# Gated hybrid block: bidirectional state-space scan, convolution branch and output projection

A Trainium2 kernel in Tile, and a series of changes to it. Each change is traced through the code, then its result is given.

The kernel normalises 512 token rows and 256 context rows, transposes them on TensorE, modulates them, and projects them with weight blocks that stream through `wall` in the order of `ORDER`. Each projection weight is split into a high and a low F32R part, so a projection other than `dt` sums three products per 128-row block in PSUM. A loop over eight groups runs the short convolution, the two-directional state scan and its gating, and later loops finish the convolution branch and the output projections, with DRAM tiles holding intermediates. The PSUM pool `pp` has the tags `px`, `m`, `pc`, `yd` and `yo`, and Tile makes every read wait for its writer and every reused slot wait for its earlier accessors. `chain` and `follow` add edges that fix only the scheduling order of chosen instructions, such as the opening TensorE sequence.

## The inputs

The reference program's inputs, by name, type and shape:

~~~text
x: float32 [1, 512, 1024]
c: float32 [1, 1024]
ctx: float32 [1, 256, 1024]
c_ctx: float32 [1024]
w_mod: float32 [1, 1024, 3072]
b_mod: float32 [1, 3072]
norm_w: float32 [1, 1024]
w_in: float32 [1, 1024, 11328]
ssm_conv_w: float32 [1, 4, 4096]
ssm_conv_b: float32 [1, 4096]
dt_bias: float32 [1, 2, 32]
a_log: float32 [1, 2, 32]
d_skip: float32 [1, 32]
ssm_norm_w: float32 [1, 2048]
w_out_ssm: float32 [1, 2048, 1024]
conf_conv_w: float32 [1, 31, 1024]
conf_conv_b: float32 [1, 1024]
conf_ln_w: float32 [1, 1024]
conf_ln_b: float32 [1, 1024]
w_out_conf: float32 [1, 1024, 1024]
w_out: float32 [1, 1024, 1024]
final_norm_w: float32 [1024]
~~~

## The kernel

This version passes the check below.

~~~python
from contextlib import ExitStack
import concourse.bass as bass
import concourse.tile as tile
from concourse import mybir
from concourse.masks import make_identity
from concourse._compat import with_exitstack
F32 = mybir.dt.float32
F32R = mybir.dt.float32r
AF = mybir.ActivationFunctionType
ALU = mybir.AluOpType
PSUM = bass.MemoryType.PSUM
DRAM = bass.MemoryType.DRAM
P = 128
D = 1024
KO = D // P
L = 512
LC = 256
LT = L + LC
NG = 8
R = 4
NCH = L // P
NCC = LC // P
EPS = 1e-6
GRID = 64
ROWS = L // GRID
TAPS = 31
UPAD = GRID + TAPS - 1
LPAD, RPAD = 48, 56
CW = L + LC + 6
CO = CW - 3
CX = L + 3
PACK = [
    ("cT", KO * 2), ("normw", KO), ("convw", 32 * 4), ("convb", 32), ("confw", KO * TAPS),
    ("confb", KO), ("lnw", KO), ("lnb", KO), ("snw", 16), ("dsk", 16), ("dtb", 1), ("alog", 1), ("bmod", 2 * KO),
]
OFF = {}
_o = 0
for _n, _w in PACK:
    OFF[_n] = (_o, _w)
    _o += _w
NPACK = _o
LAB = 4
EARLY = {0: 0, 2: 1, 4: 2, 6: 3}
def block_order():
    order = [("dt", 0)]
    n2 = 0
    for g in range(NG):
        order += [("xs", 2 * g), ("xs", 2 * g + 1), ("B", g), ("C", g), ("z", 2 * g), ("z", 2 * g + 1)]
        if g in EARLY:
            order += [("gb", EARLY[g]), ("ga", EARLY[g])]
        else:
            order += [("g2", n2)]
            n2 += 1
    ne = len(EARLY)
    order += [("g2", n2), ("g2", n2 + 1)]
    n2 += 2
    for i in range(KO - ne):
        order += [("gb", ne + i), ("ga", ne + i), ("cg", 2 * i), ("cg", 2 * i + 1), ("g1", 2 * i), ("g1", 2 * i + 1)]
        if n2 + i < KO:
            order += [("g2", n2 + i)]
    for d in range(KO):
        order += [("ws0", d), ("mg", d), ("ws1", d)]
    for d in range(KO):
        order += [("wc", d), ("wo", d)]
    return order
ORDER = block_order()
@with_exitstack
def hybrid_block(ctx: ExitStack, tc: tile.TileContext, x, cx, pack, wmod, bgate, wall, fnw, out):
    nc = tc.nc
    V, S, T, G = nc.vector, nc.scalar, nc.tensor, nc.gpsimd
    const = ctx.enter_context(tc.tile_pool(name="const", bufs=1))
    dram = ctx.enter_context(tc.tile_pool(name="dram", bufs=1, space=DRAM))
    rpad = ctx.enter_context(tc.tile_pool(name="rpool", bufs=1, side="right")).tile([P, RPAD], F32, name="rpad")
    G.memset(rpad[:, 0:1], 0.0)
    hx_stack = ExitStack()
    hpool = hx_stack.enter_context(tc.tile_pool(name="hpool", bufs=1, side="right"))
    pk = const.tile([P, NPACK], F32, name="pk")
    nc.sync.dma_start(out=pk, in_=pack)
    cwh = pk[:, OFF["confw"][0]:OFF["confw"][0] + OFF["confw"][1]].rearrange("p (k t) -> p k t", t=TAPS)
    V.tensor_scalar(cwh, cwh, 0.5, None, op0=ALU.mult)
    def pv(name):
        o, w = OFF[name]
        return pk[:, o:o + w]
    ident = const.tile([P, P], F32, name="ident")
    make_identity(nc, ident)
    tu = const.tile([P, P], F32, name="tu")
    tl = const.tile([P, P], F32, name="tl")
    ones = const.tile([P, P], F32, name="ones")
    G.memset(ones, 1.0)
    G.affine_select(out=tu, in_=ones, compare_op=ALU.is_ge, fill=0.0, base=0, pattern=[[1, P]], channel_multiplier=-1)
    G.affine_select(out=tl, in_=ones, compare_op=ALU.is_ge, fill=0.0, base=0, pattern=[[-1, P]], channel_multiplier=1)
    epsc = const.tile([P, 1], F32, name="epsc")
    G.memset(epsc, EPS)
    dtT = const.tile([P, 2, NCH + NCC, NG * R], F32, name="dtT")
    laN = const.tile([P, 2, NCH, NG * R], F32, name="laN")
    wend = const.tile([P, 2, NCH + NCC, NG * R], F32, name="wend")
    dec = const.tile([P, NCH - 1, 2, NG * R], F32, name="dec")
    ssq = const.tile([P, NG, NCH], F32, name="ssq")
    la_d = dram.tile([NCH, NG, 2 * R, P], F32, name="la_d")
    rs_d = dram.tile([NG, NCH, P], F32, name="rs_d")
    y_d = dram.tile([2 * NG, P, L], F32, name="y_d")
    cg_d = dram.tile([KO, P, L], F32, name="cg_d")
    cv_d = dram.tile([KO, P, L], F32, name="cv_d")
    m1d = dram.tile([KO, P, L], F32, name="m1_d")
    t2d = dram.tile([KO, P, L], F32, name="t2_d")
    scg = const.tile([P, KO], F32, name="scg")
    lpad = const.tile([P, LPAD], F32, name="lpad")
    G.memset(lpad[:, 0:1], 0.0)
    wpool = ctx.enter_context(tc.tile_pool(name="wpool", bufs=2))
    wctr = [0]
    def follow(ins, prev):
        tc.add_manual_dep(ins.ins, prev.ins.name,
                          mybir.DependencyInfo(mybir.DependencyClass.NoSync, mybir.DependencyReason.DATA),
                          reason="activation table order")
    loaded = []
    def prefetch(pool=wpool, tag="raw", bufs=2, queue=nc.sync):
        i = wctr[0]
        wctr[0] += 1
        raw = pool.tile([P, KO * P], F32, name="raw", tag=tag, bufs=bufs)
        queue.dma_start(out=raw, in_=wall[i])
        loaded.append((ORDER[i], raw))
    def wraw(kind, idx, *where):
        if not loaded:
            prefetch(*where)
        what, raw = loaded.pop(0)
        assert what == (kind, idx), (what, kind, idx)
        return raw
    def wblock(kind, idx):
        if kind == "dt":
            raw = wraw(kind, idx).rearrange("p (k c) -> p k c", k=KO)[:, :, 0:64]
            both = wpool.tile([P, KO, P], F32R, name="whi", tag="whi", bufs=3)
            with tc.high_priority():
                S.copy(both[:, :, 0:64], raw)
                V.tensor_sub(both[:, :, 64:128], raw, both[:, :, 0:64].bitcast(F32))
            return both, None
        raw = wraw(kind, idx).rearrange("p (k c) -> p k c", k=KO)
        hi = wpool.tile([P, KO, P], F32R, name="whi", tag="whi", bufs=3)
        lo = wpool.tile([P, KO, P], F32R, name="wlo", tag="wlo", bufs=3)
        with tc.high_priority():
            S.copy(hi, raw)
            V.tensor_sub(lo, raw, hi.bitcast(F32))
        return hi, lo
    def evac(dst, src):
        with tc.high_priority():
            S.copy(dst, src)
    def split(dst_hi, dst_lo, src):
        S.copy(dst_hi, src)
        V.tensor_sub(dst_lo, src, dst_hi.bitcast(F32))
    def log_exp_table(after):
        t = S.preload_act_table_set("natural_log_exp_and_others")
        follow(t, after)
        return t
    def rsqrt_small(pool, tag, v, scale, after=None):
        n = v.shape[1]
        m = pool.tile([P, n], F32, name=tag + "m", tag=tag + "m")
        V.tensor_scalar(m, v, scale, EPS, op0=ALU.mult, op1=ALU.add)
        r = pool.tile([P, n], F32, name=tag + "r", tag=tag + "r")
        i = S.activation(r, m, AF.Ln)
        if after is not None:
            follow(i, after)
        S.activation(r, r, AF.Exp, scale=-0.5)
        t = pool.tile([P, n], F32, name=tag + "t", tag=tag + "t")
        V.tensor_mul(t, r, r)
        V.tensor_mul(t, t, m)
        V.tensor_scalar(t, t, -0.5, 1.5, op0=ALU.mult, op1=ALU.add)
        V.tensor_mul(r, r, t)
        return r
    hx = [hpool.tile([P, KO, L], F32R, name=f"hx{i}") for i in range(2)]
    hc_stack = ExitStack()
    hcpool = hc_stack.enter_context(tc.tile_pool(name="hcpool", bufs=1, side="right"))
    hc = [hcpool.tile([P, KO, LC], F32R, name=f"hc{i}") for i in range(2)]
    pp = ctx.enter_context(tc.tile_pool(name="pp", bufs=1, space=PSUM, reuse_waits="tile"))
    pxt, pxn = ["px"], [0]
    def acc_tile():
        pxn[0] += 1
        tag = pxt[pxn[0] % len(pxt)]
        return pp.tile([P, L], F32, name="px", tag=tag, bufs=2 if tag == "px" else 1)
    taps, opened = [], {}
    def fill(n):
        while n > 0 and taps:
            try:
                next(taps[0])
                n -= 1
            except StopIteration:
                taps.pop(0)
    def conv_in(pool, pp, d):
        pb, _ = proj(pp, "gb", d)
        th = pool.tile([P, L], F32, name="th", tag="gt", bufs=GT[0])
        evac(th, pb)
        with tc.high_priority():
            t_ = S.activation(th, th, AF.Tanh, scale=0.5)
        pa, _ = proj(pp, "ga", d)
        up = pool.tile([P, ROWS, UPAD], F32, name="up", tag="up", bufs=2)
        G.memset(up[:, :, 0:TAPS // 2], 0.0)
        G.memset(up[:, :, GRID + TAPS // 2:], 0.0)
        with tc.high_priority():
            V.scalar_tensor_tensor(out=up[:, :, TAPS // 2:TAPS // 2 + GRID], in0=th.rearrange("p (r w) -> p r w", w=GRID),
                                   scalar=1.0, in1=pa.rearrange("p (r w) -> p r w", w=GRID), op0=ALU.add, op1=ALU.mult)
        return up, t_
    def conv_taps(pool, d, up, done):
        ac = [pool.tile([P, ROWS, GRID], F32, name=f"ac{i}", tag=f"ac{i}", bufs=AC[0]) for i in range(2)]
        S.activation(ac[0], up[:, :, 0:GRID], AF.Identity, scale=cwh[:, d, 0:1], bias=pv("confb")[:, d:d + 1])
        S.mul(ac[1], up[:, :, 1:1 + GRID], cwh[:, d, 1:2])
        for t in range(2, TAPS):
            a = ac[t % 2]
            V.scalar_tensor_tensor(out=a, in0=up[:, :, t:t + GRID], scalar=cwh[:, d, t:t + 1], in1=a, op0=ALU.mult, op1=ALU.add)
            if t % 2:
                yield
        V.tensor_add(ac[0], ac[0], ac[1])
        done(d, ac[0].rearrange("p r w -> p (r w)"))
    GT, AC = [1], [1]
    def products(px, pc, hi, lo, k):
        first, last = k == 0, k == KO - 1
        ins = [T.matmul(px, hi[:, k, :], hx[0][:, k, :], start=first, stop=False),
               T.matmul(px, hi[:, k, :], hx[1][:, k, :], start=False, stop=last and lo is None)]
        if pc is not None:
            ins += [T.matmul(pc, hi[:, k, :], hc[0][:, k, :], start=first, stop=False),
                    T.matmul(pc, hi[:, k, :], hc[1][:, k, :], start=False, stop=last and lo is None)]
        if lo is not None:
            ins.append(T.matmul(px, lo[:, k, :], hx[0][:, k, :], start=False, stop=last))
            if pc is not None:
                ins.append(T.matmul(pc, lo[:, k, :], hc[0][:, k, :], start=False, stop=last))
        return ins
    def proj(pool, kind, idx, with_ctx=False):
        if (kind, idx) in opened:
            return opened.pop((kind, idx))
        hi, lo = wblock(kind, idx)
        px = acc_tile()
        pc = None
        if with_ctx:
            pc = pool.tile([P, L], F32, name="pc", tag="pc", bufs=1)[:, 0:LC]
        for k in range(KO):
            products(px, pc, hi, lo, k)
        return px, pc
    with tc.tile_pool(name="st", bufs=1, reuse_waits="tile") as st:
        xt = st.tile([P, NCH, D], F32, name="xt")
        ct = st.tile([P, NCC, D], F32, name="ct")
        wms = []
        def load_mod(k):
            wm = st.tile([P, KO, 2 * P], F32, name="wm", tag="wm", bufs=KO)
            nc.sync.dma_start(out=wm, in_=wmod[k].rearrange("p (k c) -> p k c", k=KO))
            wms.append(wm)
        for t in range(NCH):
            nc.sync.dma_start(out=xt[:, t], in_=x[t * P:(t + 1) * P, :])
        load_mod(0)
        nc.sync.dma_start(out=ct, in_=cx.rearrange("(t p) d -> p t d", p=P))
        prefetch()
        load_mod(1)
        prefetch()
        for k in range(2, KO):
            load_mod(k)
        sc = st.tile([P, KO, 2], F32, name="sc")
        table = S.activation(sc, pv("cT").rearrange("p (k two) -> p k two", two=2), AF.Silu)
        V.tensor_copy(scg, sc[:, :, 0])
        scf = st.tile([P, KO, 32], F32, name="scf")
        V.memset(scf, 0.0)
        V.tensor_copy(scf[:, :, 0:2], sc)
        sel = st.tile([P, 2], F32, name="sel")
        V.tensor_reduce(sel, ident.rearrange("p (j i) -> p i j", j=4)[:, 0:2, :], axis=mybir.AxisListType.X, op=ALU.add)
        table = log_exp_table(table)
        ss = st.tile([P, NCH + NCC], F32, name="ss")
        def square(t, src):
            if t % 2:
                junk = st.tile([P, D], F32, name="junkv", tag="junkv", bufs=1)
                V.scalar_tensor_tensor(out=junk, in0=src, scalar=1.0, in1=src, op0=ALU.mult, op1=ALU.mult, accum_out=ss[:, t:t + 1])
            else:
                junk = st.tile([P, D], F32, name="junk", tag="junk", bufs=1)
                S.activation(junk, src, AF.Square, accum_out=ss[:, t:t + 1])
        def normed(t, src, r):
            if t % 2:
                V.tensor_scalar(src, src, r, None, op0=ALU.mult)
            else:
                S.mul(src, src, r)
        with tc.high_priority():
            for t in range(NCH):
                square(t, xt[:, t])
            rx = rsqrt_small(st, "rx", ss[:, 0:NCH], 1.0 / D, table)
            for t in range(NCH):
                normed(t, xt[:, t], rx[:, t:t + 1])
        for t in range(NCC):
            square(NCH + t, ct[:, t])
        rc = rsqrt_small(st, "rc", ss[:, NCH:], 1.0 / D, table)
        for t in range(NCC):
            normed(t, ct[:, t], rc[:, t:t + 1])
        tail = [None]
        def chain(ins):
            if tail[0] is not None:
                follow(ins, tail[0])
            tail[0] = ins
        dtx = pp.tile([P, L], F32, name="px", tag="yd", bufs=1)
        dtc = pp.tile([P, 2, L], F32, name="pc", tag="yo", bufs=1)[:, 0, 0:LC]
        xsx = acc_tile()
        xsc = pp.tile([P, L], F32, name="pc", tag="pc", bufs=1)[:, 0:LC]
        opened[("dt", 0)], opened[("xs", 0)] = (dtx, dtc), (xsx, xsc)
        mods = {}
        def sums(k):
            mp = pp.tile([P, L], F32, name="mp", tag="m", bufs=2)
            for i in range(KO):
                j = i % 4
                chain(T.matmul(mp[32 * j:32 * j + 32, 0:2 * P], scf[:, i], wms[k][:, i], start=(i < 4), stop=(i >= 4)))
            ms = st.tile([P, 2 * P], F32, name="ms", tag="ms", bufs=2)
            V.tensor_copy(ms, mp[:, 0:2 * P])
            mods[k] = mp[:, 2 * P:2 * P + 4].rearrange("p (s i) -> p s i", s=2), ms
        def tokens_of(k):
            hp = []
            for which, srct, n in ((0, xt, NCH), (1, ct, NCC)):
                h_ = pp.tile([P, L], F32, name=f"hp{which}", tag=("px", "m")[which], bufs=2)[:, 0:n * P]
                for t in range(n):
                    chain(T.transpose(h_[:, t * P:(t + 1) * P], srct[:, t, k * P:(k + 1) * P], ident))
                hp.append(h_)
            return hp
        def modulated(k):
            tp, ms = mods.pop(k)
            for s_ in range(2):
                chain(T.matmul(tp[:, s_], ms[:, s_ * P:(s_ + 1) * P], sel, start=True, stop=True))
            md = st.tile([P, 2, 2], F32, name="md", tag="md", bufs=2)
            V.tensor_add(md, tp, pv("bmod").rearrange("p (s k) -> p s k", s=2)[:, :, k:k + 1].broadcast_to([P, 2, 2]))
            s1 = st.tile([P, 2], F32, name="s1", tag="s1", bufs=2)
            V.tensor_scalar(s1, md[:, 1], 1.0, pv("normw")[:, k:k + 1], op0=ALU.add, op1=ALU.mult)
            hp = tokens_of(k)
            for which, n, dst in ((0, NCH, hx), (1, NCC, hc)):
                hf = st.tile([P, n * P], F32, name=f"hf{which}", tag=f"hf{which}", bufs=2)
                if which:
                    V.tensor_scalar(hf, hp[which], s1[:, which:which + 1], md[:, 0, which:which + 1], op0=ALU.mult, op1=ALU.add)
                else:
                    S.activation(hf, hp[which], AF.Identity, scale=s1[:, which:which + 1], bias=md[:, 0, which:which + 1])
                split(dst[0][:, k, :], dst[1][:, k, :], hf)
        parts = []
        def grow(k):
            if not parts:
                parts.extend([(wblock("dt", 0), dtx, dtc), (wblock("xs", 0), xsx, xsc)])
            for (hi, lo), into_x, into_c in parts:
                for ins in products(into_x, into_c, hi, lo, k):
                    chain(ins)
        with tc.high_priority():
            sums(0)
            modulated(0)
        sums(1)
        grow(0)
        prefetch()
        sums(2)
        modulated(1)
        for k in range(1, KO):
            if k + 2 < KO:
                sums(k + 2)
            if k + 1 < KO:
                modulated(k + 1)
            grow(k)
    if True:
        with tc.tile_pool(name="dtp", bufs=1, reuse_waits="tile") as dp:
            px, pc = proj(pp, "dt", 0, True)
            M2 = 64
            dr = dp.tile([M2, LT], F32, name="dr")
            dl = dp.tile([M2, LT], F32, name="dl")
            S.copy(dl[:, 0:L], px[M2:P, :])
            S.copy(dl[:, L:LT], pc[M2:P, :])
            V.scalar_tensor_tensor(out=dr[:, 0:L], in0=px[0:M2, :], scalar=pv("dtb")[0:M2, :], in1=dl[:, 0:L], op0=ALU.add, op1=ALU.add)
            V.scalar_tensor_tensor(out=dr[:, L:LT], in0=pc[0:M2, :], scalar=pv("dtb")[0:M2, :], in1=dl[:, L:LT], op0=ALU.add, op1=ALU.add)
            av = dp.tile([M2, 1], F32, name="av")
            S.activation(av, pv("alog")[0:M2, :], AF.Exp)
            na = dp.tile([M2, LT], F32, name="na")
            V.scalar_tensor_tensor(out=na, in0=dr, scalar=-1.0, in1=dr, op0=ALU.mult, op1=ALU.max)
            ee = dp.tile([M2, LT], F32, name="ee")
            S.activation(ee, na, AF.Exp, scale=-1.0)
            uu = dp.tile([M2, LT], F32, name="uu")
            V.tensor_scalar(uu, ee, 1.0, None, op0=ALU.add)
            lnu = dp.tile([M2, LT], F32, name="lnu")
            S.activation(lnu, uu, AF.Ln)
            V.scalar_tensor_tensor(out=uu, in0=uu, scalar=-1.0, in1=ee, op0=ALU.add, op1=ALU.subtract)
            V.tensor_sub(lnu, lnu, uu)
            dtv = dp.tile([M2, LT], F32, name="dtv")
            V.scalar_tensor_tensor(out=dtv, in0=dr, scalar=0.0, in1=lnu, op0=ALU.max, op1=ALU.add)
            da = dp.tile([M2, LT], F32, name="da")
            V.tensor_scalar(da, dtv, av, -1.0, op0=ALU.mult, op1=ALU.mult)
            daT = dp.tile([P, 2, NCH + NCC, NG * R], F32, name="daT")
            for src, dst in ((da, daT), (dtv, dtT)):
                tp = pp.tile([P, NCH + NCC, NG, 2, R], F32, name="tpd", tag="m", bufs=2)
                for c in range(NCH + NCC):
                    T.transpose(tp[:, c].rearrange("p g d r -> p (g d r)"), src[:, c * P:(c + 1) * P], ident[0:M2, 0:M2])
                for d in range(2):
                    V.tensor_copy(dst[:, d].rearrange("p c (g r) -> p c g r", r=R), tp[:, :, :, d, :])
            sl = dp.tile([P, P], F32, name="sl")
            su = dp.tile([P, P], F32, name="su")
            V.tensor_sub(sl, ones, tu)
            V.tensor_sub(su, ones, tl)
            pl = pp.tile([P, 2, NCH, NG * R], F32, name="pl", tag="m", bufs=2)
            T.matmul(pl[:, 0], tu, daT[:, 0, 0:NCH], start=True, stop=True)
            T.matmul(pl[:, 1], tl, daT[:, 1, 0:NCH], start=True, stop=True)
            V.tensor_scalar(laN, pl, -1.0, None, op0=ALU.mult)
            lt = pp.tile([M2, L], F32, name="lt", tag="m", bufs=2)
            laP = dp.tile([P, NCH, NG, 2, R], F32, name="laP")
            for d in range(2):
                V.tensor_copy(laP[:, :, :, d, :], pl[:, d].rearrange("p c (g r) -> p c g r", r=R))
            for c in range(NCH):
                T.transpose(lt[:, c * P:(c + 1) * P], laP[:, c].rearrange("p g d r -> p (g d r)"), ident)
            lts = dp.tile([M2, L], F32, name="lts")
            V.tensor_copy(lts, lt)
            nc.sync.dma_start(out=la_d.rearrange("c g j l -> (g j) c l"), in_=lts.rearrange("p (c l) -> p c l", l=P))
            pr = pp.tile([P, 2, NCH + NCC, NG * R], F32, name="pr", tag="m", bufs=2)
            T.matmul(pr[:, 0], sl, daT[:, 0], start=True, stop=True)
            T.matmul(pr[:, 1], su, daT[:, 1], start=True, stop=True)
            pt = pp.tile([P, 2, NCH + NCC, NG * R], F32, name="pt", tag="m", bufs=2)
            T.matmul(pt, ones, daT, start=True, stop=True)
            V.tensor_copy(wend, pr)
            V.tensor_add(wend[:, 0, NCH], wend[:, 0, NCH], pt[:, 0, NCH + 1])
            V.tensor_add(wend[:, 1, NCH + 1], wend[:, 1, NCH + 1], pt[:, 1, NCH])
            S.activation(wend, wend, AF.Exp)
            V.tensor_mul(wend, wend, dtT)
            for i in range(NCH - 1):
                S.activation(dec[:, i, 0], pt[:, 0, i], AF.Exp)
                S.activation(dec[:, i, 1], pt[:, 1, NCH - 1 - i], AF.Exp)
        with tc.tile_pool(name="sp", bufs=1, reuse_waits="tile") as sp:
            def conv(px, pc, j, name, bufs):
                n = L + 3 if pc is None else CW
                pad = sp.tile([P, CW], F32, name="pad", tag="pad", bufs=2)
                G.memset(pad[:, 0:2], 0.0)
                evac(pad[:, 2:2 + L], px)
                if pc is None:
                    G.memset(pad[:, 2 + L:3 + L], 0.0)
                else:
                    G.memset(pad[:, 2 + L:5 + L], 0.0)
                    evac(pad[:, 5 + L:5 + LT], pc)
                    G.memset(pad[:, 5 + LT:6 + LT], 0.0)
                m = n - 3
                acc = sp.tile([P, L if pc is None else CO], F32, name=name, tag=name, bufs=bufs)
                w = pv("convw").rearrange("p (j t) -> p j t", t=4)
                S.activation(acc, pad[:, 0:m], AF.Identity, scale=w[:, j, 0:1], bias=pv("convb")[:, j:j + 1])
                for t in range(1, 4):
                    V.scalar_tensor_tensor(out=acc, in0=pad[:, t:t + m], scalar=w[:, j, t:t + 1], in1=acc, op0=ALU.mult, op1=ALU.add)
                return acc, S.activation(acc, acc, AF.Silu)
            n2 = 0
            later = []
            def squares():
                while later:
                    g_, z_ = later.pop(0)
                    sq = pp.tile([P, NCH], F32, name="sq", tag="m", bufs=2)
                    V.tensor_add(z_[0], z_[0], z_[1])
                    for c in range(NCH):
                        T.matmul(sq[:, c:c + 1], z_[0][:, c * P:(c + 1) * P], ones[:, 0:1], start=True, stop=True)
                    V.tensor_copy(ssq[:, g_], sq)
            def gate2(n):
                px, _ = proj(pp, "g2", n)
                t2 = sp.tile([P, L], F32, name="t2", tag="gt", bufs=1)
                evac(t2, px)
                follow(S.activation(t2, t2, AF.Tanh, scale=0.5), last)
                nc.scalar.dma_start(out=t2d[n], in_=t2)
            for g in range(NG):
                h0 = g * R
                xs = []
                xtok = sp.tile([P, NCH + NCC, 2, P], F32, name="xtok", tag="xtok", bufs=2)
                btok = sp.tile([P, NCH + NCC, P], F32, name="btok", tag="btok", bufs=1)
                def tokens(a, dst):
                    tp = pp.tile([P, NCH, P], F32, name="tpx", tag="m", bufs=2)
                    for c in range(NCH):
                        T.transpose(tp[:, c], a[:, c * P:(c + 1) * P], ident)
                    S.copy(dst[0], tp)
                    tp = pp.tile([P, NCC, P], F32, name="tpc", tag="m", bufs=2)
                    for c in range(NCC):
                        T.transpose(tp[:, c], a[:, CX + c * P:CX + (c + 1) * P], ident)
                    S.copy(dst[1], tp)
                for t in range(2):
                    px, pc = proj(pp, "xs", 2 * g + t, True)
                    a, last = conv(px, pc, 2 * g + t, "xsT", 4)
                    xs.append(a)
                    if t == 0:
                        a0 = a
                tokens(a0, (xtok[:, 0:NCH, 0], xtok[:, NCH:, 0]))
                squares()
                el = sp.tile([P, 2, 2, L], F32, name="el", tag="el", bufs=1)
                es, las = [], []
                for c in range(NCH):
                    la = sp.tile([P, 2, R, P], F32, name="la", tag="la", bufs=LAB)
                    nc.sync.dma_start(out=la, in_=la_d[c, g].rearrange("j l -> (j l)").unsqueeze(0).broadcast_to([P, 2 * R * P]).rearrange("p (d r l) -> p d r l", d=2, r=R))
                    e = sp.tile([P, R, P], F32, name="e", tag="e", bufs=4)
                    for r in range(R):
                        S.activation(e[:, r], la[:, 0, r], AF.Identity, bias=laN[:, 0, c, h0 + r:h0 + r + 1])
                        V.scalar_tensor_tensor(out=e[:, r], in0=la[:, 1, r], scalar=laN[:, 1, c, h0 + r:h0 + r + 1], in1=e[:, r], op0=ALU.add, op1=ALU.min)
                    es.append(e)
                    las.append(la)
                px, pc = proj(pp, "B", g, True)
                tokens(a, (xtok[:, 0:NCH, 1], xtok[:, NCH:, 1]))
                bt, _ = conv(px, pc, 16 + g, "bT", 2)
                px, _ = proj(pp, "C", g)
                tokens(bt, (btok[:, 0:NCH], btok[:, NCH:]))
                cT, last = conv(px, None, 24 + g, "cT", 2)
                with tc.issue_after(last.ins):
                    for c in range(NCH):
                        for hf in range(2):
                            S.activation(el[hf * 64:(hf + 1) * 64, :, :, c * P:(c + 1) * P],
                                         las[c][hf * 64:(hf + 1) * 64].rearrange("p d (t h) l -> p d t h l", h=2)[:, :, :, hf, :], AF.Exp)
                        last = S.activation(es[c], es[c], AF.Exp)
                zs = []
                for t in range(2):
                    px, _ = proj(pp, "z", 2 * g + t)
                    z = sp.tile([P, L], F32, name="z", tag="z", bufs=2)
                    evac(z, px)
                    follow(S.activation(z, z, AF.Silu), last)
                    zs.append(z)
                if g in EARLY:
                    up, t_ = conv_in(sp, pp, EARLY[g])
                    follow(t_, last)
                    taps.append(conv_taps(sp, EARLY[g], up, lambda d, a: nc.scalar.dma_start(out=cv_d[d], in_=a)))
                else:
                    gate2(n2)
                    n2 += 1
                def xw(c, d0, d1):
                    nd = d1 - d0
                    w = sp.tile([P, nd, R, 64], F32, name=f"xw{nd}", tag=f"xw{nd}", bufs=3 if nd == 1 else 2)
                    V.tensor_mul(
                        w,
                        xtok[:, c].rearrange("p t (h q) -> p (t h) q", h=2).unsqueeze(1).broadcast_to([P, nd, R, 64]),
                        wend[:, d0:d1, c, h0:h0 + R].unsqueeze(3).broadcast_to([P, nd, R, 64]))
                    return w
                sts = []
                cp = pp.tile([P, 2, L], F32, name="cp", tag="yo", bufs=1)[:, 0].rearrange("p (d r q) -> p d r q", d=2, r=R)
                for i in range(NCC):
                    w = xw(NCH + i, 0, 2)
                    T.matmul(cp, btok[:, NCH + i], w, start=(i == 0), stop=(i == NCC - 1))
                s0 = sp.tile([P, 2, R, 64], F32, name="s0", tag="st0", bufs=1)
                evac(s0, cp)
                sts.append(s0)
                for i in range(NCH - 1):
                    cp = pp.tile([P, 2, R, 64], F32, name="cp", tag="m", bufs=2)
                    for d, c in ((0, i), (1, NCH - 1 - i)):
                        w = xw(c, d, d + 1)
                        last_cp = T.matmul(cp[:, d], btok[:, c], w[:, 0], start=True, stop=True)
                    sn = sp.tile([P, 2, R, 64], F32, name="sn", tag=f"st{i + 1}", bufs=1)
                    V.tensor_mul(sn, sts[-1], dec[:, i, :, h0:h0 + R].unsqueeze(3).broadcast_to([P, 2, R, 64]))
                    with tc.high_priority():
                        V.tensor_add(sn, sn, cp)
                    sts.append(sn)
                sps = pp.tile([P, NCH, P], F32, name="sps", tag="m", bufs=2)
                for c in range(NCH):
                    T.matmul(sps[:, c], bt[:, c * P:(c + 1) * P], cT[:, c * P:(c + 1) * P], start=True, stop=True)
                slm = sp.tile([P, NCH, P], F32, name="slm", tag="slm", bufs=1)
                sum_ = sp.tile([P, NCH, P], F32, name="sum_", tag="sum", bufs=1)
                V.tensor_mul(slm, sps, tu.unsqueeze(1).broadcast_to([P, NCH, P]))
                V.tensor_mul(sum_, sps, tl.unsqueeze(1).broadcast_to([P, NCH, P]))
                mixes = []
                for c in range(NCH):
                    e = es[c]
                    tm = sp.tile([P, R, P], F32, name="tm", tag="tm", bufs=2)
                    for r in range(R):
                        S.mul(tm[:, r], slm[:, c], dtT[:, 0, c, h0 + r:h0 + r + 1])
                    for r in range(R):
                        V.scalar_tensor_tensor(out=tm[:, r], in0=sum_[:, c], scalar=dtT[:, 1, c, h0 + r:h0 + r + 1],
                                               in1=tm[:, r], op0=ALU.mult, op1=ALU.add)
                    V.tensor_mul(e, e, tm)
                    mixes.append(e)
                for t in range(2):
                    yd = pp.tile([P, L], F32, name="yd", tag="yd", bufs=1)
                    for c in range(NCH):
                        for hf in range(2):
                            r = 2 * t + hf
                            T.matmul(yd[hf * 64:(hf + 1) * 64, c * P:(c + 1) * P],
                                     xtok[:, c, t, hf * 64:(hf + 1) * 64], mixes[c][:, r], start=True, stop=True)
                    yo = pp.tile([P, 2, L], F32, name="yo", tag="yo", bufs=1)
                    for c in range(NCH):
                        cs = slice(c * P, (c + 1) * P)
                        for d in range(2):
                            i = c if d == 0 else NCH - 1 - c
                            follow(T.matmul(yo[:, d, cs], sts[i][:, d, 2 * t:2 * t + 2].rearrange("p h q -> p (h q)"),
                                            cT[:, cs], start=True, stop=True), last_cp)
                    y = sp.tile([P, L], F32, name="y", tag="y", bufs=2)
                    jj = 2 * g + t
                    V.scalar_tensor_tensor(out=y, in0=xs[t][:, 0:L], scalar=pv("dsk")[:, jj:jj + 1], in1=yd, op0=ALU.mult, op1=ALU.add)
                    V.tensor_mul(el[:, :, t], yo, el[:, :, t])
                    V.tensor_add(y, y, el[:, 0, t])
                    V.tensor_add(y, y, el[:, 1, t])
                    V.tensor_mul(y, y, zs[t])
                    nc.scalar.dma_start(out=y_d[jj], in_=y)
                    S.activation(zs[t], y, AF.Square)
                later.append((g, zs))
                if g not in EARLY:
                    fill(100)
            for _ in range(2):
                gate2(n2)
                n2 += 1
            squares()
        hc_stack.close()
        pxt[:] = ["px", "px", "pc"]
        ln_stack = ExitStack()
        lnp = ln_stack.enter_context(tc.tile_pool(name="lnp", bufs=1, reuse_waits="tile"))
        ln = lnp.tile([P, NCH, D], F32, name="ln")
        bst = lnp.tile([P, 128], F32, name="bst")[:, 0:NCH * 12].rearrange("p (t h s) -> p t h s", h=2, s=6)
        ypool_stack = ExitStack()
        yp = ypool_stack.enter_context(tc.tile_pool(name="yp", bufs=1, reuse_waits="tile"))
        yhi = yp.tile([P, 2 * NG, L], F32R, name="yhi")
        ylo = yp.tile([P, 2 * NG, L], F32R, name="ylo")
        def gemm3(ps, d, rhi, rlo, between):
            i = 0
            for kind in ("ws0", "ws1"):
                hi, lo = wblock(kind, d)
                for k in range(KO):
                    T.matmul(ps, hi[:, k, :], rhi[:, i], start=(i == 0), stop=False)
                    T.matmul(ps, hi[:, k, :], rlo[:, i], start=False, stop=False)
                    T.matmul(ps, lo[:, k, :], rhi[:, i], start=False, stop=(i == 2 * KO - 1))
                    i += 1
                if kind == "ws0":
                    between()
        GT[0], AC[0] = 2, 2
        ready = []
        def to_tokens_all():
            while ready:
                to_tokens(*ready.pop(0))
        def to_tokens(d, a):
            tp = pp.tile([P, NCH, P], F32, name="tpl", tag="m", bufs=2)
            for t in range(NCH):
                T.transpose(tp[:, t], a[:, t * P:(t + 1) * P], ident)
            S.copy(ln[:, :, d * P:(d + 1) * P], tp)
            if d % 4 == 3:
                for t in range(NCH):
                    V.bn_stats(out=bst[:, t, d // 4], in_=ln[:, t, (d // 4) * 512:(d // 4 + 1) * 512])
        t1 = yp.tile([P, KO, L], F32, name="t1")
        ne = len(EARLY)
        for i in range(KO - ne):
            up, _ = conv_in(yp, pp, ne + i)
            taps.append(conv_taps(yp, ne + i, up, lambda d, a: ready.append((d, a))))
            if i == 0:
                    rs = rsqrt_small(yp, "rg", ssq.rearrange("p g c -> p (g c)"), 1.0 / 256)
                    tp = pp.tile([NG * NCH, P], F32, name="tpr", tag="m", bufs=2)
                    T.transpose(tp, rs, ident)
                    rsT = yp.tile([NG * NCH, P], F32, name="rsT")
                    V.tensor_copy(rsT, tp)
                    nc.sync.dma_start(out=rs_d.rearrange("g c l -> (g c) l"), in_=rsT)
                    for g in range(NG):
                        rb = yp.tile([P, L], F32, name="rb", tag="rb", bufs=2)
                        nc.scalar.dma_start(out=rb, in_=rs_d[g].rearrange("c l -> (c l)").unsqueeze(0).broadcast_to([P, L]))
                        for t in range(2):
                            jj = 2 * g + t
                            yl = yp.tile([P, L], F32, name="yl", tag="yl", bufs=2)
                            nc.scalar.dma_start(out=yl, in_=y_d[jj])
                            V.scalar_tensor_tensor(out=yl, in0=yl, scalar=pv("snw")[:, jj:jj + 1], in1=rb, op0=ALU.mult, op1=ALU.mult)
                            split(yhi[:, jj], ylo[:, jj], yl)
            for k in (2 * i, 2 * i + 1):
                pg, _ = proj(pp, "cg", k)
                zc = yp.tile([P, L], F32, name="zc", tag="gt", bufs=GT[0])
                S.activation(zc, pg, AF.Silu)
                nc.scalar.dma_start(out=cg_d[k], in_=zc)
                fill(3)
            for k in (2 * i, 2 * i + 1):
                pg, _ = proj(pp, "g1", k)
                S.activation(t1[:, k], pg, AF.Tanh, scale=0.5)
                fill(3)
            if n2 + i < KO:
                pg, _ = proj(pp, "g2", n2 + i)
                t2 = yp.tile([P, L], F32, name="t2", tag="gt", bufs=GT[0])
                S.activation(t2, pg, AF.Tanh, scale=0.5)
                nc.scalar.dma_start(out=t2d[n2 + i], in_=t2)
            if i < ne:
                cr = yp.tile([P, L], F32, name="cr", tag="cr", bufs=1)
                nc.scalar.dma_start(out=cr, in_=cv_d[i])
                to_tokens(i, cr)
            to_tokens_all()
            fill(100)
        hx_stack.close()
        vp = ctx.enter_context(tc.tile_pool(name="vp", bufs=1, side="right", reuse_waits="tile"))
        vhi = vp.tile([P, KO, L], F32R, name="vhi")
        vlo = vp.tile([P, KO, L], F32R, name="vlo")
        gp = ctx.enter_context(tc.tile_pool(name="gp", bufs=1, side="right", reuse_waits="tile"))
        gb = gp.tile([P, 2, 512], F32, name="gb")
        ga = gp.tile([P, 2, 512], F32, name="ga")
        G.memset(ga, 0.0)
        nc.scalar.dma_start(out=ga[0:1], in_=bgate.rearrange("o (n c) -> o n c", n=2))
        def gate(i):
            raw = wraw("mg", i)
            V.scalar_tensor_tensor(out=ga.rearrange("p n c -> p (n c)"), in0=raw, scalar=scg[:, i:i + 1],
                                   in1=ga.rearrange("p n c -> p (n c)"), op0=ALU.mult, op1=ALU.add)
        for d in range(KO):
            po = pp.tile([P, 2, L], F32, name="po", tag="yo", bufs=1)[:, 0] if d % 2 else pp.tile([P, L], F32, name="po", tag="yd", bufs=1)
            gemm3(po, d, yhi, ylo, lambda: gate(d))
            if d == 0:
                to_tokens_all()
                mv = yp.tile([P, NCH, 2], F32, name="mv")
                for t in range(NCH):
                    V.bn_aggr(out=mv[:, t], in_=bst[:, t])
                rl = rsqrt_small(yp, "rl", mv[:, :, 1], 1.0)
                for t in range(NCH):
                    V.tensor_scalar(ln[:, t], ln[:, t], mv[:, t, 0:1], rl[:, t:t + 1], op0=ALU.subtract, op1=ALU.mult)
            if 2 <= d <= 5:
                for k in (2 * d - 4, 2 * d - 3):
                    zc = yp.tile([P, L], F32, name="zcl", tag="yl", bufs=2)
                    nc.scalar.dma_start(out=zc, in_=cg_d[k])
                    tp = pp.tile([P, NCH, P], F32, name="tpb", tag="m", bufs=2)
                    for t in range(NCH):
                        T.transpose(tp[:, t], ln[:, t, k * P:(k + 1) * P], ident)
                    sv = yp.tile([P, L], F32, name="sv", tag="gt", bufs=GT[0])
                    last = S.activation(sv, tp.rearrange("p t c -> p (t c)"), AF.Silu, scale=pv("lnw")[:, k:k + 1], bias=pv("lnb")[:, k:k + 1])
                    V.tensor_mul(sv, sv, zc)
                    split(vhi[:, k], vlo[:, k], sv)
            with tc.high_priority():
                V.scalar_tensor_tensor(out=t1[:, d], in0=t1[:, d], scalar=1.0, in1=po, op0=ALU.add, op1=ALU.mult)
            nc.scalar.dma_start(out=m1d[d], in_=t1[:, d])
        for n in range(2):
            gbp = pp.tile([P, 512], F32, name="gbp", tag="m", bufs=2)
            T.matmul(gbp, ones, ga[:, n], start=True, stop=True)
            V.tensor_scalar(gb[:, n], gbp, 0.5, None, op0=ALU.mult)
        ypool_stack.close()
        ln_stack.close()
    with tc.tile_pool(name="fp", bufs=1, reuse_waits="tile") as fp:
        wh = fp.tile([P, KO, D], F32R, name="wh")
        wl = fp.tile([P, KO, D], F32R, name="wl")
        mhi = fp.tile([P, KO, L], F32R, name="mhi")
        mlo = fp.tile([P, KO, L], F32R, name="mlo")
        fnb = fp.tile([P, D], F32, name="fnb")
        for d in range(KO):
            po = acc_tile()
            hi, lo = wblock("wc", d)
            raw = wraw("wo", d, fp, "rawo", 2, nc.scalar)
            V.tensor_mul(raw, raw, gb.rearrange("p n c -> p (n c)"))
            split(wh[:, d], wl[:, d], raw)
            for k in range(KO):
                T.matmul(po, hi[:, k, :], vhi[:, k], start=(k == 0), stop=False)
                T.matmul(po, hi[:, k, :], vlo[:, k], start=False, stop=False)
                T.matmul(po, lo[:, k, :], vhi[:, k], start=False, stop=(k == KO - 1))
            t2 = fp.tile([P, L], F32, name="t2", tag="t2", bufs=2)
            nc.scalar.dma_start(out=t2, in_=t2d[d])
            m1 = fp.tile([P, L], F32, name="m1b", tag="m1b", bufs=1)
            nc.scalar.dma_start(out=m1, in_=m1d[d])
            mg = t2
            V.scalar_tensor_tensor(out=mg, in0=t2, scalar=1.0, in1=po, op0=ALU.add, op1=ALU.mult)
            V.tensor_add(mg, mg, m1)
            split(mhi[:, d], mlo[:, d], mg)
            if d == 4:
                nc.sync.dma_start(out=fnb, in_=fnw.broadcast_to([P, D]))
        table = log_exp_table(last)
        for t in range(NCH):
            cs = slice(t * P, (t + 1) * P)
            xr = fp.tile([P, D], F32, name="xr", tag="xr", bufs=1)
            nc.scalar.dma_start(out=xr, in_=x[cs, :])
            o = fp.tile([P, D], F32, name="o", tag="o", bufs=2)
            parts = ((0, 512), (512, 512)) if t < NCH - 1 else ((0, 512), (512, 256), (768, 256))
            s2 = fp.tile([P, 3], F32, name="s2", tag="s2", bufs=2)[:, 0:len(parts)]
            for n, (c0, cn) in enumerate(parts):
                ns = slice(c0, c0 + cn)
                po = acc_tile()[:, 0:cn]
                for k in range(KO):
                    for st_, rh, a, b in ((mhi, wh, True, False), (mhi, wl, False, False), (mlo, wh, False, True)):
                        T.matmul(po, st_[:, k, cs], rh[:, k, ns], start=(a and k == 0), stop=(b and k == KO - 1))
                V.tensor_add(o[:, ns], po, xr[:, ns])
                S.activation(xr[:, ns], o[:, ns], AF.Square, accum_out=s2[:, n:n + 1])
                V.tensor_mul(o[:, ns], o[:, ns], fnb[:, ns])
            sm = fp.tile([P, 1], F32, name="sm", tag="sm", bufs=2)
            V.tensor_reduce(sm, s2, axis=mybir.AxisListType.X, op=ALU.add)
            r = rsqrt_small(fp, "rf", sm, 1.0 / D, table)
            S.mul(o[:, 0:512], o[:, 0:512], r)
            nc.sync.dma_start(out=out[cs, 0:512], in_=o[:, 0:512])
            V.tensor_scalar(o[:, 512:D], o[:, 512:D], r, None, op0=ALU.mult)
            nc.scalar.dma_start(out=out[cs, 512:D], in_=o[:, 512:D])
    assert wctr[0] == len(ORDER)
def layout(inputs):
    import numpy as np
    f = {k: np.ascontiguousarray(v) for k, v in inputs.items()}
    w_in = f["w_in"][0]
    xe, be, ce, de = 2048, 3072, 4096, 4160
    ze, ge, cge = de + 2048, de + 4096, de + 5120
    perm = np.array([de - 64 + d * 32 + g * 4 + r for g in range(8) for d in range(2) for r in range(4)])
    dtw = np.concatenate([w_in[:, perm], np.zeros((D, 64), w_in.dtype)], axis=1)
    base = {"xs": 0, "B": xe, "C": be, "z": de, "ga": ze, "gb": ze + D, "cg": ge, "g1": cge, "g2": cge + D}
    wall = np.empty((len(ORDER), P, KO * P), np.float32)
    def cols(w, i):
        return w[:, i * P:(i + 1) * P].reshape(KO, P, P).transpose(1, 0, 2).reshape(P, KO * P)
    for n, (kind, i) in enumerate(ORDER):
        if kind == "dt":
            wall[n] = cols(dtw, 0)
        elif kind in base:
            b = base[kind]
            wall[n] = cols(w_in[:, b + i * P:b + (i + 1) * P], 0)
        elif kind in ("ws0", "ws1"):
            k0 = 0 if kind == "ws0" else D
            wall[n] = cols(f["w_out_ssm"][0][k0:k0 + D], i)
        elif kind == "mg":
            wall[n] = f["w_mod"][0][i * P:(i + 1) * P, 2 * D:]
        elif kind == "wc":
            wall[n] = cols(f["w_out_conf"][0], i)
        else:
            wall[n] = f["w_out"][0][i * P:(i + 1) * P]
    def chan(v):
        return v.reshape(-1, P).T
    def chan2(w):
        t, ch = w.shape
        return w.T.reshape(ch // P, P, t).transpose(1, 0, 2).reshape(P, -1)
    def small(v):
        p = v[0].reshape(2, 8, 4).transpose(1, 0, 2).reshape(64, 1)
        return np.concatenate([p, np.zeros((64, 1), v.dtype)], axis=0)
    cT = np.stack([chan(f["c"][0]), chan(f["c_ctx"])], axis=2).reshape(P, -1)
    parts = {
        "cT": cT, "normw": chan(f["norm_w"][0]), "convw": chan2(f["ssm_conv_w"][0]), "convb": chan(f["ssm_conv_b"][0]),
        "confw": chan2(f["conf_conv_w"][0]), "confb": chan(f["conf_conv_b"][0]), "lnw": chan(f["conf_ln_w"][0]),
        "lnb": chan(f["conf_ln_b"][0]), "snw": chan(f["ssm_norm_w"][0]), "dsk": chan(np.repeat(f["d_skip"][0], 64)),
        "bmod": chan(f["b_mod"][0][:2 * D]), "dtb": small(f["dt_bias"]), "alog": small(f["a_log"]),
    }
    pack = np.concatenate([parts[n] for n, _ in PACK], axis=1)
    wm = f["w_mod"][0]
    blocks = [np.concatenate([wm[:, k * P:(k + 1) * P], wm[:, D + k * P:D + (k + 1) * P]], axis=1) for k in range(KO)]
    wmod = np.stack([b.reshape(KO, P, 2 * P).transpose(1, 0, 2).reshape(P, -1) for b in blocks])
    return {
        "x": f["x"][0], "cx": f["ctx"][0], "pack": pack, "wmod": wmod, "bgate": f["b_mod"][:, 2 * D:], "wall": wall, "fnw": f["final_norm_w"][None, :],
    }
def kernel(**inputs):
    import numpy as np
    import concourse.bacc as bacc
    from concourse.bass_utils import run_bass_kernel_spmd
    nc = bacc.Bacc("TRN2", target_bir_lowering=False, num_devices=1)
    arrays = {k: np.ascontiguousarray(v) for k, v in layout(inputs).items()}
    args = [nc.dram_tensor(f"in_{k}", a.shape, mybir.dt.from_np(a.dtype), kind="ExternalInput").ap()
            for k, a in arrays.items()]
    o = nc.dram_tensor("out_0", (L, D), F32, kind="ExternalOutput").ap()
    with tile.TileContext(nc) as tc:
        hybrid_block(tc, *args, o)
    r = run_bass_kernel_spmd(nc, [{f"in_{k}": a for k, a in arrays.items()}], core_ids=[0])
    return r.results[0]["out_0"].reshape(1, L, D)
~~~

## The check

Each version is built for the chip and then run in the instruction-level simulator with its race detector on. The run must end, and the outputs must be finite and agree with the reference within bounds. A version can fail by a data race (a PSUM bank conflict among them), a semaphore race, a deadlock, NaN or inf, wrong values, a read of memory that it has not written, or a refusal by the build. The simulator fills memory that was never written with NaN and refuses most reads of bytes that still belong to an earlier tile. Tile gives a tile its slot at its first write; tiles of one tag take their slots in the order in which the code first writes them, while other ready work may be reordered; a deadlock over slots is found when the kernel is built.

## Change 1, to the kernel above

~~~diff
--- before.py
+++ after.py
@@ -244,10 +244,11 @@
             nc.sync.dma_start(out=xt[:, t], in_=x[t * P:(t + 1) * P, :])
         load_mod(0)
         nc.sync.dma_start(out=ct, in_=cx.rearrange("(t p) d -> p t d", p=P))
-        prefetch()
         load_mod(1)
         prefetch()
-        for k in range(2, KO):
+        load_mod(2)
+        prefetch()
+        for k in range(3, KO):
             load_mod(k)
         sc = st.tile([P, KO, 2], F32, name="sc")
         table = S.activation(sc, pv("cT").rearrange("p (k two) -> p k two", two=2), AF.Silu)
@@ -277,11 +278,11 @@
             rx = rsqrt_small(st, "rx", ss[:, 0:NCH], 1.0 / D, table)
             for t in range(NCH):
                 normed(t, xt[:, t], rx[:, t:t + 1])
-        for t in range(NCC):
-            square(NCH + t, ct[:, t])
-        rc = rsqrt_small(st, "rc", ss[:, NCH:], 1.0 / D, table)
-        for t in range(NCC):
-            normed(t, ct[:, t], rc[:, t:t + 1])
+            for t in range(NCC):
+                square(NCH + t, ct[:, t])
+            rc = rsqrt_small(st, "rc", ss[:, NCH:], 1.0 / D, table)
+            for t in range(NCC):
+                normed(t, ct[:, t], rc[:, t:t + 1])
         tail = [None]
         def chain(ins):
             if tail[0] is not None:
@@ -332,20 +333,18 @@
             for (hi, lo), into_x, into_c in parts:
                 for ins in products(into_x, into_c, hi, lo, k):
                     chain(ins)
+        sums(0)
+        sums(1)
         with tc.high_priority():
-            sums(0)
             modulated(0)
-        sums(1)
-        grow(0)
-        prefetch()
-        sums(2)
-        modulated(1)
-        for k in range(1, KO):
+        for k in range(KO):
             if k + 2 < KO:
                 sums(k + 2)
             if k + 1 < KO:
                 modulated(k + 1)
             grow(k)
+            if k == 0:
+                prefetch()
     if True:
         with tc.tile_pool(name="dtp", bufs=1, reuse_waits="tile") as dp:
             px, pc = proj(pp, "dt", 0, True)
~~~

The change issues each of the two opening weight prefetches one modulation load later, moves the context-row normalisation under high priority, and issues `sums(0)` and `sums(1)` before `modulated(0)`, with the third `prefetch()` following `grow(0)`. Two things are to be checked: whether `mp` and `hp1` can always get one of the two `m` slots in the chained order, and whether each `raw` slot is released before its next load.

`sums(k)` first writes `mp`, whose last reader is the `V.tensor_add` into `md` inside `modulated(k)`. After that line, `hp = tokens_of(k)` first writes `hp1`, whose only reader is the `V.tensor_scalar` into `hf`. Tag `m` has two slots. `sums(0)` and `sums(1)` fill both; `modulated(0)` reads the first `mp` into `md` before its `hp1` needs a slot. `sums(2)` then takes the slot of that `hp1`, `modulated(1)` frees the second `mp` for its own `hp1`, and each later trip repeats this. At every first write at most one other `m` tile has accesses still to come. The chain runs in this same order, so every slot wait points backwards.

Three `prefetch()` calls share two `raw` slots. The first two load `("dt", 0)` and `("xs", 0)`, and `grow(0)` reads both in its two `wblock` calls. The third call stands after `grow(0)`, so the slot its load needs is released by lines that stand before it, such as the copy and subtraction of the `dt` block. The loads of `xt`, `ct` and all eight `wm` tiles precede it on the sync queue, so that wait delays none of them.

Verdict: it passes the check.

Result: the version passed the check.

## Change 2, to the kernel above

~~~diff
--- before.py
+++ after.py
@@ -512,7 +512,7 @@
                         wend[:, d0:d1, c, h0:h0 + R].unsqueeze(3).broadcast_to([P, nd, R, 64]))
                     return w
                 sts = []
-                cp = pp.tile([P, 2, L], F32, name="cp", tag="yo", bufs=1)[:, 0].rearrange("p (d r q) -> p d r q", d=2, r=R)
+                cp = pp.tile([P, 2, R, 64], F32, name="cp", tag="m", bufs=2)
                 for i in range(NCC):
                     w = xw(NCH + i, 0, 2)
                     T.matmul(cp, btok[:, NCH + i], w, start=(i == 0), stop=(i == NCC - 1))
@@ -523,7 +523,7 @@
                     cp = pp.tile([P, 2, R, 64], F32, name="cp", tag="m", bufs=2)
                     for d, c in ((0, i), (1, NCH - 1 - i)):
                         w = xw(c, d, d + 1)
-                        last_cp = T.matmul(cp[:, d], btok[:, c], w[:, 0], start=True, stop=True)
+                        T.matmul(cp[:, d], btok[:, c], w[:, 0], start=True, stop=True)
                     sn = sp.tile([P, 2, R, 64], F32, name="sn", tag=f"st{i + 1}", bufs=1)
                     V.tensor_mul(sn, sts[-1], dec[:, i, :, h0:h0 + R].unsqueeze(3).broadcast_to([P, 2, R, 64]))
                     with tc.high_priority():
@@ -559,8 +559,8 @@
                         cs = slice(c * P, (c + 1) * P)
                         for d in range(2):
                             i = c if d == 0 else NCH - 1 - c
-                            follow(T.matmul(yo[:, d, cs], sts[i][:, d, 2 * t:2 * t + 2].rearrange("p h q -> p (h q)"),
-                                            cT[:, cs], start=True, stop=True), last_cp)
+                            T.matmul(yo[:, d, cs], sts[i][:, d, 2 * t:2 * t + 2].rearrange("p h q -> p (h q)"),
+                                     cT[:, cs], start=True, stop=True)
                     y = sp.tile([P, L], F32, name="y", tag="y", bufs=2)
                     jj = 2 * g + t
                     V.scalar_tensor_tensor(out=y, in0=xs[t][:, 0:L], scalar=pv("dsk")[:, jj:jj + 1], in1=yd, op0=ALU.mult, op1=ALU.add)
~~~

The change moves the first `cp` of each group from the `yo` tag to the two-slot `m` tag and removes the ordering edge from `last_cp` to the `yo` matmuls. Two things are to be checked: whether the longer run of `m` tiles always finds a slot whose earlier readers can finish, and whether each `yo` matmul reads `sts[i]` only after it is complete.

In one group the `m` tiles are first written as `tpx` and `tpc` for each of three `tokens` calls, `sq` where `later` is not empty, four `cp` tiles, then `sps`. Each is read out before the next one is written in the code: `S.copy` for the token tiles, `V.tensor_copy` for `sq`, `evac(s0, cp)` for the first `cp`, `V.tensor_add(sn, sn, cp)` for the other three, two `V.tensor_mul` for `sps`. A wait for either of the two slots therefore depends only on earlier lines. The moved `cp` holds 2 x 4 x 64 = 512 fp32, which is the one 2 KiB bank an `m` slot provides.

`sts[0]` is written by `evac`, and `sts[1]` to `sts[3]` by a `V.tensor_mul` and then a `V.tensor_add`. Each `yo` matmul reads `sts[i]`, and Tile makes that read wait for the last writer. The removed edge was `NoSync` and started at a matmul that precedes the last `V.tensor_add`, so it never supplied this wait. The last `cp` matmul still precedes every reader of `sts[3]` through the data.

Verdict: it passes the check.

Result: the version passed the check.

## Change 3, on top of change 1

~~~diff
--- before.py
+++ after.py
@@ -697,11 +697,12 @@
         ypool_stack.close()
         ln_stack.close()
     with tc.tile_pool(name="fp", bufs=1, reuse_waits="tile") as fp:
+        fnb = fp.tile([P, D], F32, name="fnb")
+        nc.scalar.dma_start(out=fnb, in_=fnw.broadcast_to([P, D]))
         wh = fp.tile([P, KO, D], F32R, name="wh")
         wl = fp.tile([P, KO, D], F32R, name="wl")
         mhi = fp.tile([P, KO, L], F32R, name="mhi")
         mlo = fp.tile([P, KO, L], F32R, name="mlo")
-        fnb = fp.tile([P, D], F32, name="fnb")
         for d in range(KO):
             po = acc_tile()
             hi, lo = wblock("wc", d)
@@ -712,7 +713,7 @@
                 T.matmul(po, hi[:, k, :], vhi[:, k], start=(k == 0), stop=False)
                 T.matmul(po, hi[:, k, :], vlo[:, k], start=False, stop=False)
                 T.matmul(po, lo[:, k, :], vhi[:, k], start=False, stop=(k == KO - 1))
-            t2 = fp.tile([P, L], F32, name="t2", tag="t2", bufs=2)
+            t2 = fp.tile([P, L], F32, name="t2", tag="t2", bufs=1)
             nc.scalar.dma_start(out=t2, in_=t2d[d])
             m1 = fp.tile([P, L], F32, name="m1b", tag="m1b", bufs=1)
             nc.scalar.dma_start(out=m1, in_=m1d[d])
~~~

The change declares `fnb` first in the `fp` pool, loads it there on the scalar queue in addition to the existing load, and gives `t2` one slot instead of two. Two things are to be checked: whether the bytes given to `fnb` are released by earlier tiles before its early load, and whether each `t2` is fully read by `split` before the next load overwrites it.

`fp` opens after `ypool_stack.close()` and `ln_stack.close()`, so the early write to `fnb` may fall on bytes of `ln` or of a `yp` tile. The last reads of `ln` are the transposes at `d` = 5, which cover `k` = 6 and 7. `yhi`, `ylo` and `t1` are last used at `d` = 7, in `gemm3` and in the store to `m1d`. All of these stand before the new load, and Tile's release of a tile depends on all its accessors, so the load waits for those whose bytes it takes and for nothing later. The load at `d == 4` writes the same `fnw` data again and is ordered behind the first write. `V.tensor_mul(o[:, ns], o[:, ns], fnb[:, ns])` follows both.

`mg = t2` makes one tile carry the load, the `V.scalar_tensor_tensor`, the `V.tensor_add` and `split`. The two reads of `split`, `S.copy` and `V.tensor_sub`, end its use within trip `d`. The load of trip `d + 1` takes the single slot after both, so each of the eight values is consumed first. One slot fewer also shrinks `fp` by 2 KiB.

Verdict: it passes the check.

Result: the version passed the check.

## Change 4, on top of change 1

~~~diff
--- before.py
+++ after.py
@@ -310,7 +310,7 @@
                     chain(T.transpose(h_[:, t * P:(t + 1) * P], srct[:, t, k * P:(k + 1) * P], ident))
                 hp.append(h_)
             return hp
-        def modulated(k):
+        def modulated(k, hp):
             tp, ms = mods.pop(k)
             for s_ in range(2):
                 chain(T.matmul(tp[:, s_], ms[:, s_ * P:(s_ + 1) * P], sel, start=True, stop=True))
@@ -318,7 +318,6 @@
             V.tensor_add(md, tp, pv("bmod").rearrange("p (s k) -> p s k", s=2)[:, :, k:k + 1].broadcast_to([P, 2, 2]))
             s1 = st.tile([P, 2], F32, name="s1", tag="s1", bufs=2)
             V.tensor_scalar(s1, md[:, 1], 1.0, pv("normw")[:, k:k + 1], op0=ALU.add, op1=ALU.mult)
-            hp = tokens_of(k)
             for which, n, dst in ((0, NCH, hx), (1, NCC, hc)):
                 hf = st.tile([P, n * P], F32, name=f"hf{which}", tag=f"hf{which}", bufs=2)
                 if which:
@@ -336,12 +335,12 @@
         sums(0)
         sums(1)
         with tc.high_priority():
-            modulated(0)
+            modulated(0, tokens_of(0))
         for k in range(KO):
             if k + 2 < KO:
                 sums(k + 2)
             if k + 1 < KO:
-                modulated(k + 1)
+                modulated(k + 1, tokens_of(k + 1))
             grow(k)
             if k == 0:
                 prefetch()
@@ -522,7 +521,7 @@
                     cp = pp.tile([P, 2, R, 64], F32, name="cp", tag="m", bufs=2)
                     for d, c in ((0, i), (1, NCH - 1 - i)):
                         w = xw(c, d, d + 1)
-                        last_cp = T.matmul(cp[:, d], btok[:, c], w[:, 0], start=True, stop=True)
+                        T.matmul(cp[:, d], btok[:, c], w[:, 0], start=True, stop=True)
                     sn = sp.tile([P, 2, R, 64], F32, name="sn", tag=f"st{i + 1}", bufs=1)
                     V.tensor_mul(sn, sts[-1], dec[:, i, :, h0:h0 + R].unsqueeze(3).broadcast_to([P, 2, R, 64]))
                     with tc.high_priority():
@@ -558,8 +557,8 @@
                         cs = slice(c * P, (c + 1) * P)
                         for d in range(2):
                             i = c if d == 0 else NCH - 1 - c
-                            follow(T.matmul(yo[:, d, cs], sts[i][:, d, 2 * t:2 * t + 2].rearrange("p h q -> p (h q)"),
-                                            cT[:, cs], start=True, stop=True), last_cp)
+                            T.matmul(yo[:, d, cs], sts[i][:, d, 2 * t:2 * t + 2].rearrange("p h q -> p (h q)"),
+                                     cT[:, cs], start=True, stop=True)
                     y = sp.tile([P, L], F32, name="y", tag="y", bufs=2)
                     jj = 2 * g + t
                     V.scalar_tensor_tensor(out=y, in0=xs[t][:, 0:L], scalar=pv("dsk")[:, jj:jj + 1], in1=yd, op0=ALU.mult, op1=ALU.add)
~~~

The change calls `tokens_of` before the body of `modulated` runs, so the chained transposes precede the `sel` matmuls, and removes the edge from `last_cp` to the `yo` matmuls. Two things are to be checked: whether `hp1` can get an `m` slot while earlier `mp` tiles await their `md` read, and whether the `yo` matmuls still wait for the `sts` tiles they read.

Tag `m` has two slots. `sums(0)` first writes one `mp` and `sums(1)` another, so both are taken. In `modulated(0, tokens_of(0))` Python evaluates the argument before the body, so `tokens_of(0)` issues its transposes next: four into `hp0` of tag `px`, then two into `hp1`, which needs an `m` slot.

The first `mp` is released after the `V.tensor_add` that writes `md`. That read needs the two `sel` matmuls into `tp`, and `chain` has placed them behind the transposes into `hp1`. The second `mp` is last read in `modulated(1, ...)`, further down the same chain. So `hp1` waits for a slot, the slot waits for `md`, `md` waits for the `sel` matmuls, and those wait for `hp1`: two slots held, none free.

At the second place each `yo` matmul reads `sts[i]`, and Tile orders it behind the `evac` or `V.tensor_add` that writes it without the `last_cp` edge. That place holds, but the scan lies beyond the closed circle; the products of `grow(0)` also stand behind it and keep their `whi` blocks.

Verdict: it deadlocks.

Result: the version deadlocked.

~~~text
DeadlockException: Deadlock detected!
Tile hp1_221 (needed by I-222, InstMatmult from kernel.py::310) is waiting for a slot of tag 'm' of pool 'pp' (bufs=2); all of that tag's slots are held by mp_194, mp_205.
Tile whi_768 (needed by I-770, InstTensorCopy from kernel.py::140) is waiting for a slot of tag 'whi' (without tag= or offset=, a tile's tag is its name) of pool 'wpool' (bufs=3); all of that tag's slots are held by whi_271, whi_274, whi_645.
Tile raw_907 (needed by I-908, InstDMACopy from kernel.py::120) is waiting for a slot of tag 'raw' (without tag= or offset=, a tile's tag is its name) of pool 'wpool' (bufs=2); all of that tag's slots are held by raw_766, raw_844.
If the tiles on a line above must be live at the same time, raise bufs= for their tag or give some of them another tag.
[cut]
~~~

## Change 5, on top of change 1

~~~diff
--- before.py
+++ after.py
@@ -558,8 +558,8 @@
                         cs = slice(c * P, (c + 1) * P)
                         for d in range(2):
                             i = c if d == 0 else NCH - 1 - c
-                            follow(T.matmul(yo[:, d, cs], sts[i][:, d, 2 * t:2 * t + 2].rearrange("p h q -> p (h q)"),
-                                            cT[:, cs], start=True, stop=True), last_cp)
+                            T.matmul(yo[:, d, cs], sts[i][:, d, 2 * t:2 * t + 2].rearrange("p h q -> p (h q)"),
+                                     cT[:, cs], start=True, stop=True)
                     y = sp.tile([P, L], F32, name="y", tag="y", bufs=2)
                     jj = 2 * g + t
                     V.scalar_tensor_tensor(out=y, in0=xs[t][:, 0:L], scalar=pv("dsk")[:, jj:jj + 1], in1=yd, op0=ALU.mult, op1=ALU.add)
~~~

The change removes the ordering edge that placed the `yo` matmuls after `last_cp` and leaves the matmuls themselves as they were. Two things are to be checked: whether each `yo` matmul still waits for the instruction that completes its `sts[i]`, and whether `yo` takes the single `yo` slot only after `evac` has read the first `cp` from it.

`sts[0]` is written by `evac(s0, cp)`; `sts[1]`, `sts[2]` and `sts[3]` are each written by `V.tensor_mul` and completed by `V.tensor_add(sn, sn, cp)`. The `yo` matmul for chunk `c` and direction `d` reads `sts[i]` with `i` from 0 to 3. Tile records this as a read after a write and makes TensorE wait for the completing instruction. The removed `follow` carried a `NoSync` edge between two TensorE instructions, so it set only their scheduling order. For `sts[3]` the order persists through the data: the third `cp` in tag `m`, then the add, then the matmul. A matmul that reads `sts[0]` may now run before a later `cp`, and neither touches the other's tile.

Tag `yo` has one slot, and its first writes in a group come in the order `cp`, `yo` for `t` = 0, `yo` for `t` = 1. The sole reader of `cp` is `evac`, which stands before both. The first `yo` write therefore waits for that copy, and the second waits for `V.tensor_mul(el[:, :, t], yo, el[:, :, t])`. Both waits point to earlier lines.

Verdict: it passes the check.

Result: the version passed the check.

## Change 6, to the kernel above

~~~diff
--- before.py
+++ after.py
@@ -230,20 +230,27 @@
         if with_ctx:
             pc = pool.tile([P, L], F32, name="pc", tag="pc", bufs=1)[:, 0:LC]
         for k in range(KO):
-            products(px, pc, hi, lo, k)
+            first, last = k == 0, k == KO - 1
+            T.matmul(px, hi[:, k, :], hx[0][:, k, :], start=first, stop=False)
+            T.matmul(px, hi[:, k, :], hx[1][:, k, :], start=False, stop=False)
+            if with_ctx:
+                T.matmul(pc, hi[:, k, :], hc[0][:, k, :], start=first, stop=False)
+                T.matmul(pc, hi[:, k, :], hc[1][:, k, :], start=False, stop=False)
+            T.matmul(px, lo[:, k, :], hx[0][:, k, :], start=False, stop=last)
+            if with_ctx:
+                T.matmul(pc, lo[:, k, :], hc[0][:, k, :], start=False, stop=last)
         return px, pc
     with tc.tile_pool(name="st", bufs=1, reuse_waits="tile") as st:
         xt = st.tile([P, NCH, D], F32, name="xt")
         ct = st.tile([P, NCC, D], F32, name="ct")
         wms = []
         def load_mod(k):
-            wm = st.tile([P, KO, 2 * P], F32, name="wm", tag="wm", bufs=KO)
+            wm = st.tile([P, KO, 2 * P], F32, name="wm", tag="wm", bufs=4)
             nc.sync.dma_start(out=wm, in_=wmod[k].rearrange("p (k c) -> p k c", k=KO))
             wms.append(wm)
         for t in range(NCH):
             nc.sync.dma_start(out=xt[:, t], in_=x[t * P:(t + 1) * P, :])
         load_mod(0)
-        nc.sync.dma_start(out=ct, in_=cx.rearrange("(t p) d -> p t d", p=P))
         prefetch()
         load_mod(1)
         prefetch()
~~~

The change writes the matmuls of `products` out inside `proj`, reduces `wm` from `KO` slots to four, and removes the `nc.sync.dma_start` whose destination is `ct`. Two things are to be checked: whether each later `wm` load can wait for the `sums` call that frees its slot without blocking what that call needs, and whether `ct` is written before `square` and `tokens_of` read it.

With four `wm` slots, `load_mod(4)` to `load_mod(7)` wait for the tiles read by `sums(0)` to `sums(3)`. Those calls and the chained work between them need `xt`, the first four `wm` tiles and the two `raw` blocks of `grow(0)`. On the sync queue every one of these loads is issued ahead of the load for `k` = 4, so no slot wait blocks its own release. The matmuls written out in `proj` match `products` for a present `lo`; the `dt` block, whose `lo` is `None`, leaves `proj` early through `opened`.

`ct` is declared by `ct = st.tile([P, NCC, D], F32, name="ct")`, and the removed `dma_start` was its only load. The remaining lines that touch it are `square(NCH + t, ct[:, t])`, `normed(t, ct[:, t], rc[:, t:t + 1])` and the transposes in `tokens_of`. `normed` writes `ct` only by scaling what it reads, and `square` reads it before that. The `AF.Square` activation for `t` = 0 thus takes 1024 columns that nothing has written. On a chip the context rows would be leftover bytes, so this is a real fault.

Verdict: it reads memory that it has not written, or goes out of bounds.

Result: the version read memory that it had not written, or went out of bounds.

~~~text
RuntimeError: Attempt to read data for sbuf tensor ct_116 (id: 25) accessed memory that's uninitialized
~~~
